# A change to a kernel

A Trainium2 kernel in raw Bass. Each change is traced through the code before it is run; then its result is given, and at the end why.

## The inputs

From the reference program:

~~~python
D_MODEL = 1024
BATCH = 1
SEQ = 256
DEPTH = 2
EPS = 1e-6
D_MIX = D_MODEL
LRU_WIDTH = D_MIX // 2
LRU_BLOCKS = 8
LRU_BLOCK_W = LRU_WIDTH // LRU_BLOCKS
LRU_C = 8.0
CONV_W = 4
N_HEADS = 8
QK_NOPE = 64
QK_ROPE = 32
V_HEAD = 64
Q_LORA = 256
KV_LORA = 128
ROPE_THETA = 10000.0
Q_BLOCK = 128
IN_SPLITS = (LRU_WIDTH, 2 * LRU_WIDTH, 2 * LRU_WIDTH + Q_LORA,
             2 * LRU_WIDTH + Q_LORA + KV_LORA)
IN_COLS = 2 * LRU_WIDTH + Q_LORA + KV_LORA + QK_ROPE
D_FF_DENSE = 2816
N_EXPERTS = 8
TOP_K = 2
D_FF_EXPERT = 1792
N_DENSE = (DEPTH + 1) // 2
N_MOE = DEPTH // 2
kernel_name = "hymba_rglru_mla_moe_trunk"
_drawn_inputs = setup_inputs
def setup_inputs(seed: int = 0) -> dict:
    key = jax.random.key(seed)
    ks = jax.random.split(key, 32)
    f32 = jnp.float32
    def nrm(k, shape, fan_in):
        return jax.random.normal(k, shape, f32) * (fan_in ** -0.5)
    def gain(k, shape):
        return 1.0 + 0.02 * jax.random.normal(k, shape, f32)
    def bias(k, shape):
        return 0.02 * jax.random.normal(k, shape, f32)
    u = jax.random.uniform(ks[10], (DEPTH, LRU_WIDTH), f32, minval=0.9, maxval=0.999)
    a0 = u ** (1.0 / LRU_C)
    lru_lambda = jnp.log(a0) - jnp.log1p(-a0)
    return {
        "x": jax.random.normal(ks[0], (BATCH, SEQ, D_MODEL), f32),
        "positions": jnp.broadcast_to(jnp.arange(SEQ, dtype=jnp.int32), (BATCH, SEQ)),
        "norm_mix": gain(ks[1], (DEPTH, D_MODEL)),
        "w_in": nrm(ks[2], (DEPTH, D_MODEL, IN_COLS), D_MODEL),
        "conv_w": nrm(ks[3], (DEPTH, CONV_W, LRU_WIDTH), CONV_W),
        "conv_b": bias(ks[4], (DEPTH, LRU_WIDTH)),
        "lru_wa": nrm(ks[5], (DEPTH, LRU_BLOCKS, LRU_BLOCK_W, LRU_BLOCK_W), LRU_BLOCK_W),
        "lru_ba": bias(ks[6], (DEPTH, LRU_BLOCKS, LRU_BLOCK_W)),
        "lru_wx": nrm(ks[7], (DEPTH, LRU_BLOCKS, LRU_BLOCK_W, LRU_BLOCK_W), LRU_BLOCK_W),
        "lru_bx": bias(ks[8], (DEPTH, LRU_BLOCKS, LRU_BLOCK_W)),
        "lru_lambda": lru_lambda,
        "q_norm": gain(ks[11], (DEPTH, Q_LORA)),
        "w_uq": nrm(ks[12], (DEPTH, Q_LORA, N_HEADS * (QK_NOPE + QK_ROPE)), Q_LORA),
        "kv_norm": gain(ks[13], (DEPTH, KV_LORA)),
        "w_ukv": nrm(ks[14], (DEPTH, KV_LORA, N_HEADS * (QK_NOPE + V_HEAD)), KV_LORA),
        "w_out": nrm(ks[15], (DEPTH, D_MIX, D_MODEL), D_MIX),
        "norm_ffn": gain(ks[16], (DEPTH, D_MODEL)),
        "dense_w_gate": nrm(ks[17], (N_DENSE, D_MODEL, D_FF_DENSE), D_MODEL),
        "dense_w_up": nrm(ks[18], (N_DENSE, D_MODEL, D_FF_DENSE), D_MODEL),
        "dense_w_down": nrm(ks[19], (N_DENSE, D_FF_DENSE, D_MODEL), D_FF_DENSE),
        "router_w": nrm(ks[20], (N_MOE, D_MODEL, N_EXPERTS), D_MODEL),
        "expert_w_gate": nrm(ks[21], (N_MOE, N_EXPERTS, D_MODEL, D_FF_EXPERT), D_MODEL),
        "expert_w_up": nrm(ks[22], (N_MOE, N_EXPERTS, D_MODEL, D_FF_EXPERT), D_MODEL),
        "expert_w_down": nrm(ks[23], (N_MOE, N_EXPERTS, D_FF_EXPERT, D_MODEL), D_FF_EXPERT),
        "norm_final": gain(ks[24], (D_MODEL,)),
    }
def setup_inputs(seed=0):
    import zlib
    import numpy as np
    out = dict(_drawn_inputs(seed))
    spreads = {}
    factors = {'lru_ba': 21.452, 'lru_bx': 8.0, 'q_norm': 5.045, 'kv_norm': 3.364, 'norm_final': 8.116}
    for name, (base, spread) in spreads.items():
        noise = np.random.default_rng([zlib.crc32(name.encode()), seed]).standard_normal(out[name].shape)
        drawn = base * np.exp(spread * noise) if base else spread * noise
        out[name] = __import__('jax').numpy.asarray(drawn.astype(out[name].dtype))
    for name, factor in factors.items():
        out[name] = (out[name] * factor).astype(out[name].dtype)
    return out
~~~

## The kernel

This version passes the check below. Parts that the changes do not touch are left out, as marked.

~~~python
import math
from contextlib import ExitStack
import numpy as np
# ... lines 4 to 10 stand in the diff
AX = mybir.AxisListType.X
EPS = 1e-6
CONV_W = 4
N_HEADS = 8
QK_NOPE, QK_ROPE, V_HEAD = 64, 32, 64
QK = QK_NOPE + QK_ROPE
HALF = QK_ROPE // 2
ROPE_THETA = 10000.0
TOP_K = 2
LRU_C = 8.0
RAW = 7
SPLIT = 3
# ... lines 23 to 28 stand in the diff
    DEPTH, D, IN_COLS = w_in.shape
    SEQ = x.shape[1]
    NB = SEQ // P
    KT = D // P
    LW = conv_w.shape[2]
    LT = LW // P
    QL, KVL = w_uq.shape[1], w_ukv.shape[1]
    CT = (QL + KVL) // P
    ZT = IN_COLS - 2 * LW
    E = expert_w_gate.shape[1]
    DENSE_UNITS = dense_w_gate.shape[2] // FW
    UNITS = expert_w_gate.shape[3] // FW
# ... lines 41 to 43 left out
    assert NB == 2 and DEPTH == 2 and KT == 8 and LT == 4 and UNITS == 7 and SEQ == 256
# ... lines 45 to 63 left out
    with ctx:
        def sb(name, shape, dt=F32):
            return ctx.enter_context(nc.sbuf_tensor(name, shape, dt))
        def sem(name):
            return ctx.enter_context(nc.semaphore(name))
# ... lines 69 to 71 left out
        xs = sb("xs", [P, NB, D])
        xn = sb("xn", [P, NB, D])
        act_hi = sb("act_hi", [P, KT, SEQ], F32R)
        act_lo = sb("act_lo", [P, KT, SEQ], F32R)
# ... lines 76 to 89 left out
        vv = sb("vv", [P, NB, N_HEADS, V_HEAD])
        cn = tr[:, 0:CT, :].rearrange("p t n -> p (t n)").rearrange("p (b n) -> p b n", b=NB)
        qcat = xn[:, :, 0:N_HEADS * QK].rearrange("p b (h d) -> p b h d", h=N_HEADS)
# ... lines 93 to 99 left out
        ident = sb("ident", [P, P])
        mask = sb("mask", [P, 3 * P])
        rows = yg[0:102, 3, 0:P]
        prm = sb("prm", [P, 102])
        lru_c = sb("lru_c", [P, 4, DEPTH * LT])
# ... lines 105 to 117 left out
        mhalf = sb("mhalf", [P, 4])
        mx = sb("mx", [P, 2, 2])
        nmx = sb("nmx", [P, 2, 2])
        rs = sb("rs", [P, 2, 2])
        ri = sb("ri", [P, 2, 2])
        grow = xc[:, :, :].rearrange("p t n -> p (t n)")
        sg = yg[:, 0:2, :]
        hid = yg[:, 2:4, :]
# ... lines 126 to 144 stand in the diff
        rw = gg[:, 3, 0:KT * E]
        rw_hi, rw_lo = (w[:, 0, 1, 0:KT * E] for w in (sm_hi, sm_lo))
        lg, top, topi, topf = (gg[:, 2, 16 * k:16 * k + 16].rearrange("p (b e) -> p b e", b=NB) for k in range(4))
        topi = topi.bitcast(U32)
        oh = gg[:, 2, 64:64 + 2 * NB * E].rearrange("p (k b e) -> p k b e", k=2, b=NB)
        pick = gg[:, 3, 64:80].rearrange("p (b e) -> p b e", b=NB)
        gates, place = (gg[:, 3, 80 + NB * JOBS * k:80 + NB * JOBS * (k + 1)].rearrange("p (b e) -> p b e", b=NB) for k in range(2))
        i8 = sb("i8", [P, E])
# ... lines 153 to 157 left out
        bank = [ctx.enter_context(nc.psum_tensor(f"bank{i}", [P, 512], F32)) for i in range(8)]
        landed = [sem(f"landed{i}") for i in range(RAW)]
        hi_made, lo_made = sem("hi_made"), sem("lo_made")
        used = sem("used")
        x_in = [sem(f"x_in{b}") for b in range(NB)]
        rows_in, pos_in, rw_in, wout_s = sem("rows_in"), sem("pos_in"), sem("rw_in"), sem("stored")
        bd_in, grow_in = sem("bd_in"), sem("grow_in")
        bd_zero, consts = sem("bd_zero"), sem("consts")
        prm_t, prm_r = sem("prm_t"), sem("prm_r")
        lam_e, lru_r = sem("lam_e"), sem("lru_r")
        angle_r, trig_r = sem("angle_r"), sem("trig_r")
        ss_r, rstd_r, xn_v = sem("ss_r"), sem("rstd_r"), sem("xn_v")
        nT, nT_hi, nT_lo = sem("nT"), sem("nT_hi"), sem("nT_lo")
        xl_r, yg_r = sem("xl_r"), sem("yg_r")
        zss_r, zrstd_r, cn_r, kr_r, kr_c = sem("zss_r"), sem("zrstd_r"), sem("cn_r"), sem("kr_r"), sem("kr_c")
        cT, cT_hi, cT_lo = sem("cT"), sem("cT_hi"), sem("cT_lo")
        q_c, q_r, k_r, v_r = sem("q_c"), sem("q_r"), sem("k_r"), sem("v_r")
        xc_r, gate_p, gate_t = sem("xc_r"), sem("gate_p"), sem("gate_t")
        decay_r, a_r = sem("decay_r"), sem("a_r")
        sq_r, gin_r, gth_r, gg_r, iw_r = sem("sq_r"), sem("gin_r"), sem("gth_r"), sem("gg_r"), sem("iw_r")
        lru_o, lru_lo = sem("lru_o"), sem("lru_lo")
        qkT_p, qkT_r, s_p, s_r, p_r, pn_r, pT_p, pT_r, o_p, o_hi, o_lo = (
            sem("qkT_p"), sem("qkT_r"), sem("s_p"), sem("s_r"), sem("p_r"), sem("pn_r"), sem("pT_p"),
            sem("pT_r"), sem("o_p"), sem("o_hi"), sem("o_lo"))
        mix_r, first_rows = sem("mix_r"), sem("first_rows")
# ... lines 183 to 191 stand in the diff
        out_r = sem("out_r")
        a_ch, v_ch, g_ch = sem("scalar_step"), sem("vector_step"), sem("pool_step")
        def stepper(eng, s):
            n = [0]
            def step(*ins):
                n[0] += 1
                ins[-1].then_inc(s, 1)
                eng.wait_ge(s, n[0])
# ... lines 200 to 210 left out
        def mix_sources(l):
# ... lines 212 to 216 left out
            yield w_ukv.shape[2], KVL // P, by_tile(w_ukv[l])
            for k in range(0, KT, 2):
                yield D, 2, wout[:, k:k + 2, :]
        def load_ffn(eng, order, first, gate, up, down, i=0, pairs=True):
            g, u = by_tile(gate), by_tile(up)
            d = down.rearrange("(s p j) n -> s j p n" if pairs else "(s j p) n -> s j p n", p=P, j=2)
            for c, (kind, s, k) in enumerate(order):
                r = raw[:, raw_slot(first, c), :]
                eng.wait_ge(lo_made, nth(first, c, i) - RAW + 1)
                if kind == "gu":
                    dst = r.rearrange("p (k w n) -> p k w n", k=4, w=2)
                    for w, src in enumerate((g, u)):
                        eng.dma_start(dst[:, :, w, :], src[:, 4 * k:4 * k + 4, s * FW:(s + 1) * FW]
                                      ).then_inc(landed[raw_slot(first, c)], 16)
                else:
                    for j in range(2):
                        h = slice(j * CHUNK // 2, (j + 1) * CHUNK // 2)
# ... lines 234 to 281 left out
        def act_dense_ops(act, gu_done):
# ... lines 283 to 285 left out
            def split(s):
                act.wait_ge(hid_r, s + 1)
                act.activation(two(sm_hi[:, s % SLOTS]), two(hid), ACT.Copy).then_inc(hT_hi, 1)
            return finish, split
        def vec_dense_ops(dve):
# ... lines 291 to 295 left out
            def split(s):
                dve.wait_ge(hT_hi, s + 1)
                dve.tensor_tensor(two(sm_lo[:, s % SLOTS]), two(hid), two(sm_hi[:, s % SLOTS]).bitcast(F32),
                                  ALU.subtract).then_inc(hT_lo, 1)
            return finish, split
        def act_unit_ops(act, u0, t0, gu_done):
# ... lines 302 to 304 left out
            def turned(s):
                act.wait_ge(hT_p, t0 + s + 1)
                act.activation(sm_hi[:, s % SLOTS, 0, :], bank[6 + s % 2][:, 0:FW], ACT.Copy).then_inc(hT_hi, 1)
            return finish, turned
        def vec_unit_ops(dve, u0):
# ... lines 310 to 312 left out
            def turned(s):
                dve.wait_ge(hT_hi, u0 + s + 1)
                dve.tensor_tensor(sm_lo[:, s % SLOTS, 0, :], bank[6 + s % 2][:, 0:FW],
                                  sm_hi[:, s % SLOTS, 0, :].bitcast(F32), ALU.subtract).then_inc(hT_lo, 1)
# ... lines 317 to 319 left out
        def _(sp):
            for b in range(NB):
                sp.dma_start(xs[:, b, :], x[0, b * P:(b + 1) * P, :]).then_inc(x_in[b], 16)
            def load_mix(l, c0, c1):
                first = FIRST["mix", l]
                for c, (wd, k, src) in tuple(enumerate(mix_sources(l)))[c0:c1]:
# ... lines 326 to 329 left out
                    for j in range(2):
                        ks, ns = ((slice(j * k // 2, (j + 1) * k // 2), slice(0, wd)) if k > 1 else
                                  (slice(0, 1), slice(j * wd // 2, (j + 1) * wd // 2)))
                        sp.dma_start(dst[:, ks, ns], src[:, ks, ns]).then_inc(landed[s], 16)
            def load_gates(l):
                for w, src in enumerate((lru_wa, lru_wx)):
# ... lines 336 to 340 left out
            for v in (norm_mix.rearrange("l (k p) -> (l k) p", p=P),
                      norm_ffn.rearrange("l (k p) -> (l k) p", p=P),
# ... lines 343 to 349 left out
                sp.dma_start(rows[r0:r0 + v.shape[0], :], v).then_inc(rows_in, 16)
                r0 += v.shape[0]
# ... lines 352 to 367 left out
            sp.wait_ge(jobs_r, 1)
# ... lines 369 to 373 left out
            for b in range(NB):
                sp.wait_ge(out_r, b + 1)
                sp.dma_start(out[0, b * P:(b + 1) * P, :], xn[:, b, :]).then_inc(wout_s, 16)
            sp.wait_ge(wout_s, 16 * NB)
        @block.gpsimd
        def _(pool):
# ... lines 380 to 382 left out
            for j in range(HALF):
                pool.memset(inv[:, j:j + 1], float(np.float32(1.0) / np.float32(ROPE_THETA) ** np.float32(j / HALF)))
            pool.memset(xl[:, :, 0:CONV_W - 1], 0.0)
            step(pool.memset(ident[:], 0.0))
            pool.affine_select(out=ident[:], in_=ident[:], compare_op=ALU.not_equal, fill=1.0, base=0,
# ... lines 388 to 392 left out
            pool.iota(i8[:], pattern=[[1, E]], base=0, channel_multiplier=0,
                      allow_small_or_imprecise_dtypes=True).then_inc(consts, 1)
            def rms(k):
                for b in range(NB):
                    pool.wait_ge(ss_r, NB * k + b + 1)
                    step(pool.tensor_scalar(mean[:, b:b + 1], ssq[:, b:b + 1], 1.0 / D, EPS, ALU.mult, ALU.add))
                    pool.tensor_tensor(rstd[:, b:b + 1], mean[:, b:b + 1], mhalf[:, 0:1], ALU.pow).then_inc(rstd_r, 1)
            for l in range(DEPTH):
                rms(2 * l)
                pool.wait_ge(zss_r, l + 1)
                for w, n in enumerate((QL, KVL)):
# ... lines 404 to 416 left out
                pool.wait_ge(xc_r, l + 1)
                step(pool.tensor_scalar(tb[:], tb[:], 1.0, 1.0, ALU.mult, ALU.add))
                pool.tensor_tensor(tb[:], tb[:], xc[:], ALU.mult).then_inc(iw_r, 1)
                pool.wait_ge(gth_r, l + 1)
                step(pool.tensor_scalar(gg[:], gg[:], 1.0, 1.0, ALU.mult, ALU.add))
                pool.tensor_tensor(gg[:], gg[:], yg[:], ALU.mult).then_inc(gg_r, 1)
                pool.wait_ge(lru_o, l + 1)
                step(pool.tensor_copy(act_hi[:, 0:LT, :], ts[:]))
# ... lines 425 to 431 stand in the diff
                    pool.memset(ones, 1.0)
# ... lines 433 to 446 stand in the diff
            step = stepper(act, a_ch)
            def hi(first, c, width=CHUNK, i=0):
                act.wait_ge(landed[raw_slot(first, c)], 32 * raw_turn(first, c, i))
                if isinstance(i, int) and i == 0 and first + c < SPLIT:
                    pass
                else:
                    act.wait_ge(used, nth(first, c, i) - SPLIT + 1)
                act.activation(w_hi[:, split_slot(first, c), 0:width], raw[:, raw_slot(first, c), 0:width],
                               ACT.Copy).then_inc(hi_made, 1)
            def squares(ready):
                for b in range(NB):
                    act.wait_ge(*ready(b))
                    act.activation(xn[:, b, :], xs[:, b, :], ACT.Square, accum_out=ssq[:, b:b + 1]).then_inc(ss_r, 1)
            def norm(k, ready):
                squares(ready)
            def norm_split(k, gain0):
                for j in range(4):
                    act.wait_ge(nT, 4 * k + j + 1)
                    for t in range(2):
                        kt = 2 * j + t
                        ins = act.activation(act_hi[:, kt, :], bank[4 - 4 * (k % 2) + j][:, t * SEQ:(t + 1) * SEQ], ACT.Copy,
                                             scale=prm[:, gain0 + kt:gain0 + kt + 1])
                    ins.then_inc(nT_hi, 1)
            for l in range(DEPTH):
# ... lines 471 to 479 left out
                norm_split(2 * l, l * KT)
                if l == 0:
                    hi(first, 1, 4 * ZT)
                    act.activation(lru_c[:, 0, :], prm[:, 88:96], ACT.Exp, scale=-1.0).then_inc(lam_e, 1)
# ... lines 484 to 496 left out
                for j in range(2):
                    ins = act.activation(xl[:, 2 * j:2 * j + 2, CONV_W - 1:],
                                         bank[4 + j][:].rearrange("p (t n) -> p t n", t=2), ACT.Copy)
                ins.then_inc(xl_r, 1)
                act.wait_ge(cT, l + 1)
                for t in range(CT):
                    g = 96 + 2 * l + t if t < QL // P else 100 + l
                    ins = act.activation(c_hi[:, t, :], bank[2 + t // 2][:, (t % 2) * SEQ:(t % 2 + 1) * SEQ], ACT.Copy,
                                         scale=prm[:, g:g + 1])
# ... lines 506 to 508 left out
                hi(first, 7, KVL // P * w_ukv.shape[2])
# ... lines 510 to 512 left out
                for t in range(LT):
                    c = l * LT + t
                    ins = act.activation(ta[:, t, :], bank[t // 2][:, (t % 2) * SEQ:(t % 2 + 1) * SEQ], ACT.Tanh,
                                         scale=0.5, bias=lru_c[:, 1, c:c + 1])
                step(ins)
                for t in range(LT):
                    c = l * LT + t
                    ins = act.activation(tr[:, t, :], ta[:, t, :], ACT.Tanh, scale=lru_c[:, 0, c:c + 1],
# ... lines 521 to 523 left out
                for j in range(2):
                    ins = act.activation(yg[:, 2 * j:2 * j + 2, :], bank[6 + j][:].rearrange("p (t n) -> p t n", t=2), ACT.Copy)
                ins.then_inc(yg_r, 1)
                act.wait_ge(gate_p, 2 * l + 2)
                for t in range(LT):
                    c = l * LT + t
                    ins = act.activation(tb[:, t, :], bank[2 + t // 2][:, (t % 2) * SEQ:(t % 2 + 1) * SEQ], ACT.Tanh,
                                         scale=0.5, bias=lru_c[:, 2, c:c + 1])
                ins.then_inc(gate_t, 1)
                act.wait_ge(decay_r, l + 1)
                act.activation(ts[:], tr[:], ACT.Sqrt, scale=-1.0).then_inc(sq_r, 1)
                def gelu():
                    act.wait_ge(gin_r, l + 1)
                    act.activation(gg[:], gg[:], ACT.Tanh, scale=math.sqrt(2.0 / math.pi)).then_inc(gth_r, 1)
                def recurrence():
                    for t in range(LT):
                        c = l * LT + t
                        ins = act.activation(ta[:, t, :], ta[:, t, :], ACT.Exp, scale=lru_c[:, 3, c:c + 1],
                                             bias=lru_c[:, 3, c:c + 1])
                    ins.then_inc(a_r, 1)
                def qk_turn(h):
# ... lines 545 to 548 left out
                    act.activation(qkT[:, h % 2, :], bank[h % 2][0:QK, :], ACT.Copy).then_inc(qkT_r, 1)
                def exps(h):
                    n = N_HEADS * l + h
                    act.wait_ge(s_r, n + 1)
                    for j, (c0, c1) in enumerate(((0, P), (P, 3 * P))):
                        ins = act.activation(pr[:, h % 2, c0:c1], pr[:, h % 2, c0:c1], ACT.Exp, scale=SCALE,
                                             bias=nmx[:, h % 2, j:j + 1], accum_out=rs[:, h % 2, j:j + 1])
                    ins.then_inc(p_r, 1)
                def p_turn(h):
# ... lines 558 to 561 left out
                    act.activation(pT[:, h % 2, :], bank[4 + h % 2][:, 0:3 * P], ACT.Copy).then_inc(pT_r, 1)
                def o_split(g):
                    act.wait_ge(o_p, N_HEADS * l + 4 * g + 4)
                    act.activation(act_hi[:, LT + 2 * g:LT + 2 * g + 2, :],
                                   bank[6 + g][:].rearrange("p (t n) -> p t n", t=2), ACT.Copy).then_inc(o_hi, 1)
# ... lines 567 to 582 left out
                hi(first, 11)
                f0 = EXPERT0 if l else FIRST["dense", 0]
                hi(f0, 0)
                hi(f0, 1)
                norm(2 * l + 1, lambda b: (mix_r, NB * l + b + 1))
                if l == 0:
                    norm_split(1, 16)
                    dense(act_dense_ops(act, lambda s: nth(f0, DENSE_ORDER.index(("gu", s, 1))) + 1), lambda c: hi(f0, c))
# ... lines 591 to 616 stand in the diff
                    act.activation(y_hi[:, 512 * k:512 * k + 512], bank[2 + k][:], ACT.Copy).then_inc(yg_hi, 1)
            def matrix(j):
                act.wait_ge(sT_p, j + 1)
                if not isinstance(j, int):
                    act.wait_ge(sc_p, j)
                act.activation(sel_t[:], bank[7][:, 0:NB * P].rearrange("p (b n) -> p b n", b=NB),
                               ACT.Copy).then_inc(sT_r, 1)
            def job(i, more):
# ... lines 625 to 633 left out
            act.wait_ge(jobs_r, 1)
# ... lines 635 to 641 left out
        def _(dve):
            step = stepper(dve, v_ch)
            def lo(first, c, width=CHUNK, i=0):
                s = split_slot(first, c)
                dve.wait_ge(hi_made, nth(first, c, i) + 1)
                dve.tensor_tensor(w_lo[:, s, 0:width], raw[:, raw_slot(first, c), 0:width],
                                  w_hi[:, s, 0:width].bitcast(F32), ALU.subtract).then_inc(lo_made, 1)
            def norm(k):
                for b in range(NB):
                    dve.wait_ge(rstd_r, NB * k + b + 1)
                    dve.tensor_scalar(xn[:, b, :], xs[:, b, :], rstd[:, b:b + 1], None, ALU.mult).then_inc(xn_v, 1)
            def norm_split(k, gain0):
                for j in range(4):
                    dve.wait_ge(nT_hi, 4 * k + j + 1)
                    for t in range(2):
                        kt = 2 * j + t
                        ins = dve.scalar_tensor_tensor(out=act_lo[:, kt, :], in0=bank[4 - 4 * (k % 2) + j][:, t * SEQ:(t + 1) * SEQ],
                                                       scalar=prm[:, gain0 + kt:gain0 + kt + 1],
                                                       in1=act_hi[:, kt, :].bitcast(F32), op0=ALU.mult, op1=ALU.subtract)
                    ins.then_inc(nT_lo, 1)
            dve.wait_ge(prm_t, 1)
            dve.tensor_copy(prm[:], bank[0][:, 0:102]).then_inc(prm_r, 1)
            def rope(dst, src, b, heads):
# ... lines 665 to 667 left out
                for j in range(2):
                    hs = slice(HALF * j, HALF * j + HALF)
# ... lines 670 to 672 left out
                dve.tensor_tensor(dst[:, :, 0:HALF], ra[:, :, 0:HALF], rb[:, :, HALF:], ALU.subtract)
                return dve.tensor_tensor(dst[:, :, HALF:], ra[:, :, HALF:], rb[:, :, 0:HALF], ALU.add)
            for l in range(DEPTH):
                first = FIRST["mix", l]
                norm(2 * l)
                if l == 0:
                    dve.wait_ge(pos_in, 16)
                    step(dve.tensor_copy(pos_f[:], pos_i[:]))
                    dve.wait_ge(consts, 1)
# ... lines 682 to 690 left out
                    c2 = float(np.float32(2 * math.pi - c1))
# ... lines 692 to 699 left out
                norm_split(2 * l, l * KT)
                if l == 0:
                    lo(first, 1, 4 * ZT)
                    dve.wait_ge(prm_r, 1)
                    dve.tensor_scalar(lru_c[:, 1:3, :], prm[:, 72:88].rearrange("p (w c) -> p w c", w=2), 0.5, None, ALU.mult)
# ... lines 705 to 722 left out
                def conv(j):
                    for t in range(LT):
                        w = 32 + (l * CONV_W + j) * LT + t
                        src = xl[:, t, j:j + SEQ]
                        if j == CONV_W - 1:
                            cb = 64 + l * LT + t
                            ins = dve.tensor_scalar(xc[:, t, :], src, prm[:, w:w + 1], prm[:, cb:cb + 1], ALU.mult, ALU.add)
                        else:
                            ins = dve.scalar_tensor_tensor(out=xc[:, t, :], in0=src, scalar=prm[:, w:w + 1], in1=xc[:, t, :],
# ... lines 732 to 740 left out
                for t in range(CT):
                    g = 96 + 2 * l + t if t < QL // P else 100 + l
                    ins = dve.scalar_tensor_tensor(out=c_lo[:, t, :], in0=bank[2 + t // 2][:, (t % 2) * SEQ:(t % 2 + 1) * SEQ],
                                                   scalar=prm[:, g:g + 1], in1=c_hi[:, t, :].bitcast(F32),
                                                   op0=ALU.mult, op1=ALU.subtract)
# ... lines 746 to 750 left out
                lo(first, 7, KVL // P * w_ukv.shape[2])
# ... lines 752 to 782 left out
                for part, made in ((0, k_r), (1, v_r)):
                    for b in range(NB):
                        for j in range(2):
                            src = bank[4 + 2 * j + b][:].rearrange("p (h d) -> p h d", h=4)
                            hs = slice(4 * j, 4 * j + 4)
# ... lines 788 to 792 left out
                def mask_max(h):
# ... lines 794 to 797 left out
                    for j, (c0, c1) in enumerate(((0, P), (P, 3 * P))):
# ... lines 799 to 802 left out
                def normalise(h):
# ... lines 804 to 806 left out
                    for j, (c0, c1) in enumerate(((0, P), (P, 3 * P))):
                        ins = dve.tensor_scalar(pr[:, h % 2, c0:c1], pr[:, h % 2, c0:c1], ri[:, h % 2, j:j + 1], None, ALU.mult)
                    ins.then_inc(pn_r, 1)
                def o_split(g):
                    dve.wait_ge(o_hi, 2 * l + g + 1)
                    a = slice(LT + 2 * g, LT + 2 * g + 2)
                    dve.tensor_tensor(act_lo[:, a, :], bank[6 + g][:].rearrange("p (t n) -> p t n", t=2),
                                      act_hi[:, a, :].bitcast(F32), ALU.subtract).then_inc(o_lo, 1)
# ... lines 815 to 839 left out
                if l == 0:
                    norm_split(1, 16)
                    dense(vec_dense_ops(dve), lambda c: lo(f0, c))
                    lo(FIRST["mix", 1], 0, 4 * ZT)
                    lo(FIRST["mix", 1], 1, 4 * ZT)
                    dve.wait_ge(first_rows, 2)
                    for b in range(NB):
                        if b:
                            dve.wait_ge(used, FIRST["mix", 1])
                        for j in range(2):
                            ins = dve.tensor_tensor(xs[:, b, 512 * j:512 * j + 512], xs[:, b, 512 * j:512 * j + 512], bank[2 * b + j][:], ALU.add)
# ... lines 851 to 856 stand in the diff
            dve.wait_ge(lg_p, 2)
            step(dve.tensor_copy(lg, bank[7][:, 0:NB * E].rearrange("p (b e) -> p b e", b=NB)))
            for b in range(NB):
                ins = dve.max(top[:, b, :], lg[:, b, :])
            step(ins)
            dve.tensor_tensor(dif[:].unsqueeze(2), top[:, :, 0:1], top[:, :, 1:2], ALU.subtract).then_inc(lg_r, 1)
            for b in range(NB):
                ins = dve.max_index(topi[:, b, :], top[:, b, :], lg[:, b, :])
            step(ins)
            step(dve.tensor_copy(topf, topi))
            for b in range(NB):
                for k in range(TOP_K):
# ... lines 869 to 877 stand in the diff
            step(dve.tensor_scalar(tw[:, 0, :], tw[:, 0, :], 0.5, 0.5, ALU.mult, ALU.add))
            for b in range(NB):
                ins = dve.tensor_scalar(gates[:, b, 0:E], oh[:, 0, b, :], tw[:, 0, b:b + 1], None, ALU.mult)
            step(ins)
            for b in range(NB):
                ins = dve.scalar_tensor_tensor(out=gates[:, b, 0:E], in0=oh[:, 1, b, :], scalar=tw[:, 1, b:b + 1], in1=gates[:, b, 0:E],
                                               op0=ALU.mult, op1=ALU.add)
            step(ins)
            dve.wait_ge(place_p, 1)
            over, upto = (jb[:, k, :] for k in range(2))
            dve.tensor_scalar(over, bank[7][:, NB * E:(NB + 1) * E], P + 0.5, None, ALU.is_gt).then_inc(sc_r, NB)
            step(dve.scalar_tensor_tensor(out=place[:, :, 0:E], in0=bank[7][:, 0:NB * E].rearrange("p (b e) -> p b e", b=NB),
                                          scalar=1.0, in1=pick, op0=ALU.add, op1=ALU.mult))
            step(dve.tensor_scalar(place[:, :, 0:E], place[:, :, 0:E], -1.0, None, ALU.add))
            def matrix(j):
                if not isinstance(j, int):
                    dve.wait_ge(sT_p, j)
                for b in range(NB):
                    ins = dve.tensor_copy(cur[:, 0, b:b + 1], place[:, b, bass.ds(j, 1)])
# ... lines 897 to 916 stand in the diff
                    w = slice(512 * k, 512 * k + 512)
                    dve.wait_ge(yg_hi, 2 * i + k + 1)
                    dve.tensor_tensor(y_lo[:, w], bank[2 + k][:], y_hi[:, w].bitcast(F32), ALU.subtract).then_inc(yg_lo, 1)
            def token_gates(i):
                for b in range(NB):
                    ins = dve.tensor_copy(cur[:, 1, b:b + 1], gates[:, b, bass.ds(i, 1)])
                ins.then_inc(gate_r, 1)
                dve.wait_ge(gate_r, i + 1)
            def add(i, b):
                dve.wait_ge(sc_p, i + 1)
                for j in range(2):
                    w = slice(512 * j, 512 * j + 512)
                    ins = dve.scalar_tensor_tensor(out=xs[:, b, w], in0=bank[2 * b + j][:], scalar=cur[:, 1, b:b + 1],
# ... lines 930 to 943 left out
            step(dve.tensor_tensor_scan(upto, over, over, 0.0, ALU.add, ALU.max))
            for j in range(MORE):
                ins = dve.scalar_tensor_tensor(out=hit[j], in0=upto, scalar=float(j + 1), in1=over, op0=ALU.is_equal, op1=ALU.mult)
# ... lines 947 to 952 left out
            dve.tensor_copy(jobs[:], jf[:]).then_inc(jobs_r, 1)
# ... lines 954 to 962 left out
            step(dve.tensor_scalar(place[:, :, E:E + MORE], place[:, :, E:E + MORE], -1.0, None, ALU.add))
            job_start(vec_unit_ops(dve, DENSE_U), lambda c: lo(EXPERT0, c) if c > 2 else None, lambda: None,
                      lambda: None, lambda: None)
            last = dve.value_load(jobs[0:1, 0:1], min_val=E - 1, max_val=E - 1 + MORE)
            with dve.Fori(0, last) as i:
                job(i, True)
            job(last, False)
# ... lines 970 to 976 stand in the diff
                                         op0=ALU.mult, op1=ALU.mult).then_inc(out_r, 1)
        @block.tensor
        def _(pe):
            def chunk(first, c, i=0):
                pe.wait_ge(lo_made, nth(first, c, i) + 1)
                return split_slot(first, c)
            def three(o, a_h, a_l, b_h, b_l, start, stop, **k):
# ... lines 984 to 986 left out
            def dense_gate_up(s):
                if s >= 2:
                    pe.wait_ge(hid_r, s - 1)
                for k in range(2):
                    c = DENSE_ORDER.index(("gu", s, k))
                    sl = chunk(FIRST["dense", 0], c)
                    for kk in range(4):
# ... lines 994 to 996 left out
                        for w in range(2):
                            for j in range(2):
                                o = bank[4 + 2 * (s % 2) + w][:, j * SEQ:(j + 1) * SEQ]
                                m = slice((2 * kk + w) * FW + j * P, (2 * kk + w) * FW + (j + 1) * P)
                                ins = three(o, w_hi[:, sl, m], w_lo[:, sl, m], act_hi[:, kt, :], act_lo[:, kt, :],
                                            start=(kt == 0 and j == 0), stop=(kt == KT - 1), skip_group_check=True)
                    ins.then_inc(used, 1)
            def dense_down(s):
                sl = chunk(FIRST["dense", 0], DENSE_ORDER.index(("down", s, 0)))
                pe.wait_ge(hT_lo, s + 1)
                for b in range(NB):
                    for j in range(2):
                        m = slice(b * P, (b + 1) * P)
                        for n in range(2):
                            w = slice(j * D + 512 * n, j * D + 512 * (n + 1))
# ... lines 1012 to 1017 left out
            def expert_products(u0, i):
                def gate_up(s):
                    if s != 1:
                        pe.wait_ge(hid_r, u0 + max(s - 1, 0))
                    for k in range(2):
                        sl = chunk(EXPERT0, EXPERT_ORDER.index(("gu", s, k)), i)
                        for kk in range(4):
                            kt = 4 * k + kk
                            n = slice(kk * 2 * FW, (kk + 1) * 2 * FW)
                            ins = three(bank[4 + s % 2][:], act_hi[:, kt, 0:P], act_lo[:, kt, 0:P], w_hi[:, sl, n], w_lo[:, sl, n],
                                        start=(kt == 0), stop=(kt == KT - 1))
                        ins.then_inc(used, 1)
                def turn(s):
# ... lines 1031 to 1034 left out
                    for j in range(2):
                        ins = pe.transpose(bank[6 + s % 2][:, j * P:(j + 1) * P], h[:, j, :], ident[:])
                    ins.then_inc(hT_p, 1)
                def down(s):
                    sl = chunk(EXPERT0, EXPERT_ORDER.index(("down", s, 0)), i)
                    pe.wait_ge(hT_lo, u0 + s + 1)
                    for j in range(2):
                        m = slice(j * P, (j + 1) * P)
                        for n in range(2):
                            w = slice(j * D + 512 * n, j * D + 512 * (n + 1))
# ... lines 1045 to 1049 left out
            def norm_turn(k):
                for b in range(NB):
                    pe.wait_ge(xn_v, NB * k + b + 1)
                    for kt in range(KT):
                        c = (kt % 2) * SEQ + b * P
                        ins = pe.transpose(bank[4 - 4 * (k % 2) + kt // 2][:, c:c + P], xn[:, b, kt * P:(kt + 1) * P], ident[:])
                        if b and kt % 2:
                            ins.then_inc(nT, 1)
            pe.wait_ge(consts, 1)
            pe.wait_ge(rows_in, 16 * 9)
            pe.transpose(bank[0][:, 0:102], rows, ident[0:102, 0:102]).then_inc(prm_t, 1)
            pe.wait_ge(prm_r, 1)
            for l in range(DEPTH):
                first = FIRST["mix", l]
                norm_turn(2 * l)
                for k in range(2):
# ... lines 1066 to 1068 left out
                    for kk in range(4):
# ... lines 1070 to 1072 left out
                        for b in range(NB):
                            m = slice(b * P, (b + 1) * P)
                            ins = three(bank[b][:, 0:ZT], act_hi[:, kt, m], act_lo[:, kt, m], wh[:, kk, :], wl[:, kk, :],
                                        start=(kt == 0), stop=(kt == KT - 1))
                    ins.then_inc(used, 1)
                def wide_product(chunks, banks):
                    for c, k in chunks:
# ... lines 1080 to 1082 left out
                        for kk in range(4):
                            kt = 4 * k + kk
                            for t in range(LT):
                                o = bank[banks + t // 2][:, (t % 2) * SEQ:(t % 2 + 1) * SEQ]
                                m = slice(t * P, (t + 1) * P)
                                ins = three(o, wh[:, kk, m], wl[:, kk, m], act_hi[:, kt, :], act_lo[:, kt, :],
                                            start=(kt == 0 and t % 2 == 0), stop=(kt == KT - 1), skip_group_check=True)
# ... lines 1090 to 1093 left out
                for t in range(CT):
                    for b in range(NB):
                        c = (t % 2) * SEQ + b * P
                        ins = pe.transpose(bank[2 + t // 2][:, c:c + P], cn[:, b, t * P:(t + 1) * P], ident[:])
# ... lines 1098 to 1105 left out
                for b in range(NB):
                    m = slice(b * P, (b + 1) * P)
                    for j in range(2):
                        n = slice(j * 4 * QK, (j + 1) * 4 * QK)
# ... lines 1110 to 1127 left out
                for b in range(NB):
                    m = slice(b * P, (b + 1) * P)
                    for j in range(2):
                        n = slice(j * 512, (j + 1) * 512)
# ... lines 1132 to 1134 left out
                def qk_turn(h):
# ... lines 1136 to 1138 left out
                    for b in range(NB):
                        pe.transpose(bank[h % 2][0:QK, b * P:(b + 1) * P], qcat[:, b, h, :], ident[:])
                    for b in range(NB):
                        ins = pe.transpose(bank[h % 2][0:QK, SEQ + b * P:SEQ + (b + 1) * P], kcat[:, b, h, :], ident[:])
# ... lines 1143 to 1151 left out
                def p_turn(h):
# ... lines 1153 to 1156 left out
                    for src, dst in ((0, 0), (P, P), (2 * P, 2 * P)):
                        ins = pe.transpose(bank[4 + h % 2][:, dst:dst + P], pr[:, h % 2, src:src + P], ident[:])
                    ins.then_inc(pT_p, 1)
                def values(h):
                    n = N_HEADS * l + h
                    pe.wait_ge(pT_r, n + 1)
                    r = slice((h % 2) * V_HEAD, (h % 2 + 1) * V_HEAD)
# ... lines 1164 to 1171 left out
                def out_product(c):
                    s = chunk(first, 8 + c)
                    for b in range(NB):
                        for kk in range(2):
                            kt = 2 * c + kk
                            for j in range(2):
                                m, n = slice(b * P, (b + 1) * P), slice(kk * D + 512 * j, kk * D + 512 * (j + 1))
                                ins = three(bank[2 * b + j][:], act_hi[:, kt, m], act_lo[:, kt, m], w_hi[:, s, n], w_lo[:, s, n],
                                            start=(kt == 0), stop=(kt == KT - 1))
# ... lines 1181 to 1212 left out
            pe.wait_ge(rw_r, 1)
            for kt in range(KT):
                if kt % 2 == 0:
                    pe.wait_ge(nT_lo, 4 * 3 + kt // 2 + 1)
                n = slice(kt * E, (kt + 1) * E)
                ins = three(bank[6][0:E, 0:SEQ], rw_hi[:, n], rw_lo[:, n], act_hi[:, kt, :], act_lo[:, kt, :],
                            start=(kt == 0), stop=(kt == KT - 1))
            ins.then_inc(lg_p, 1)
            pe.wait_ge(lgT_r, 1)
            for b in range(NB):
                ins = pe.transpose(bank[7][:, b * E:(b + 1) * E], lgT[:, b * P:(b + 1) * P], ident[0:E, 0:E])
            ins.then_inc(lg_p, 1)
            pe.wait_ge(pick_r, 1)
            pe.wait_ge(consts, 2)
            pe.matmul(bank[7][:, 0:E], before, pick[:, 0, :], start=True, stop=True)
            pe.matmul(bank[7][:, E:2 * E], before, pick[:, 1, :], start=True, stop=False)
            pe.matmul(bank[7][:, E:2 * E], ones, pick[:, 0, :], start=False, stop=True)
            for b in range(NB):
                ins = pe.matmul(bank[7][:, 2 * E:3 * E], ones, pick[:, b, :], start=(b == 0), stop=(b == NB - 1))
            ins.then_inc(place_p, 1)
            def products(j):
                return expert_products(DENSE_U + UNITS * j, j)
# ... lines 1235 to 1248 stand in the diff
                for j in range(2):
                    pe.wait_ge(yg_lo, 2 * i + j + 1)
                    w = slice(512 * j, 512 * (j + 1))
                    for b in range(NB):
                        pe.matmul(bank[2 * b + j][:], sel_t[:, b, :], y_lo[:, w], start=True, stop=False)
                        ins = pe.matmul(bank[2 * b + j][:], sel_t[:, b, :], y_hi[:, w], start=False, stop=True)
                ins.then_inc(sc_p, 1)
            def job_begin(j):
                gate_up, turn, down = products(j)
                pe.wait_ge(xT_lo, j + 1)
# ... lines 1259 to 1265 stand in the diff
                gate_up, turn, down = products(i)
                for s in range(2, UNITS):
                    gate_up(s)
                    if s == 2:
                        pe.wait_ge(sT_r, i + 1)
                    turn(s - 1)
                    if s == 2:
                        pe.wait_ge(sc_r, NB * i + 1)
                    down(s - 2)
                if more:
                    gather(i + 1)
                turn(UNITS - 1)
                down(UNITS - 2)
                down(UNITS - 1)
                if more:
# ... lines 1281 to 1286 stand in the diff
            with pe.Fori(0, last) as i:
                job(i, True)
            job(last, False)
_INS = ['x', 'positions', 'norm_mix', 'w_in', 'conv_w', 'conv_b', 'lru_wa', 'lru_ba', 'lru_wx', 'lru_bx',
        'lru_lambda', 'q_norm', 'w_uq', 'kv_norm', 'w_ukv', 'w_out', 'norm_ffn', 'dense_w_gate',
        'dense_w_up', 'dense_w_down', 'router_w', 'expert_w_gate', 'expert_w_up', 'expert_w_down',
        'norm_final']
def kernel(**inputs):
# ... lines 1295 to 1298 left out
    for name in _INS:
        a = np.ascontiguousarray(inputs[name])
        arrays[f"in_{name}"] = a
        args.append(nc.dram_tensor(f"in_{name}", a.shape, mybir.dt.from_np(a.dtype), kind="ExternalInput").ap())
    out = nc.dram_tensor("out_x", inputs["x"].shape, F32, kind="ExternalOutput").ap()
    trunk(nc, *args, out)
    return _run(nc, [arrays], core_ids=[0]).results[0]["out_x"]
~~~

## The check

Each version is built for the chip and then run in the instruction-level simulator with its race detector on. The run must end, and the outputs must be finite and agree with the reference within bounds. A version can fail by a data race, a semaphore race, a deadlock, NaN or inf, wrong values, a read of memory that it has not written, or a refusal by the build. The simulator fills memory that was never written with NaN and refuses most reads of bytes that still belong to an earlier tile. The race detector takes semaphore waits and drains, with what follows from them, as order. Queue order serves between TensorE's matmuls and transposes, except in the row-tile case below; on another engine it does not order a compute instruction's write after an earlier compute instruction's read, whatever the distance. It also counts as data races, when nothing orders them, two engines on one PSUM bank and 32-partition quadrant, reads included; two matmuls from different row tiles of one tiling mode into one bank and quadrant; and two Pool instructions in which different Q7 cores both read or both write the same 16 partitions, the cores being counted from each operand's start partition. A wait on an engine's compute instruction covers its earlier compute instructions. Most reads of SBUF or PSUM bytes last written under another tensor's name are refused, padding included.

## Change 1, to the kernel above

~~~diff
--- before.py
+++ after.py
@@ -4,7 +4,7 @@
 import concourse.bass as bass
 from concourse import mybir
 P = 128
-BF16 = mybir.dt.bfloat16
+F16 = mybir.dt.float16
 F32, F32R, I32, U32 = mybir.dt.float32, mybir.dt.float32r, mybir.dt.int32, mybir.dt.uint32
 ALU = mybir.AluOpType
 ACT = mybir.ActivationFunctionType
@@ -23,6 +23,7 @@
 CHUNK = 2048
 FW = 256
 MASKED = -1e30
+LIFT = 4096.0
 def trunk(nc, x, positions, norm_mix, w_in, conv_w, conv_b, lru_wa, lru_ba, lru_wx, lru_bx,
           lru_lambda, q_norm, w_uq, kv_norm, w_ukv, w_out, norm_ffn, dense_w_gate, dense_w_up,
           dense_w_down, router_w, expert_w_gate, expert_w_up, expert_w_down, norm_final, out):
@@ -126,19 +127,20 @@
         expert_at = [mixer_base]
         def over(name, shape, dt=F32R):
             at = (expert_at[0] + 31) // 32 * 32
-            expert_at[0] = at + (2 if dt == BF16 else 4) * int(np.prod(shape[1:]))
+            expert_at[0] = at + (2 if dt == F16 else 4) * int(np.prod(shape[1:]))
             assert expert_at[0] <= mixer_end
             return nc.alloc_sbuf_tensor_at(name, shape, dt, offset=at)
         y_hi, y_lo = over("y_hi", [P, D]), over("y_lo", [P, D])
         sel_t = over("sel_t", [P, NB, P])
-        xg = [over(f"xg{k}", [P, NB, D], BF16) for k in range(3)]
-        sel = over("sel", [P, NB, P], BF16)
-        xgain = over("xgain", [P, NB, D], F32)
+        xg = [over(f"xg{k}", [P, NB, D], F16) for k in range(2)]
+        sel = over("sel", [P, NB, P], F16)
+        sel_low = over("sel_low", [P, NB, P], F16)
+        left = over("left", [P, NB, D], F32)
         wide = over("wide", [P, 2, MORE, NB, E], F32)
         lgT = nc.alloc_sbuf_tensor_at("lgT", [E, SEQ], F32, offset=(expert_at[0] + 31) // 32 * 32)
         expert_at[0] = (expert_at[0] + 31) // 32 * 32 + 4 * SEQ
         cur = over("cur", [P, 2, NB], F32)
-        ident_b = over("ident_b", [P, P], BF16)
+        ident_h = over("ident_h", [P, P], F16)
         before = gg[:, 0, 0:P]
         ones = gg[:, 0, P:2 * P]
         slot = gg[:, 1, 0:P]
@@ -183,9 +185,9 @@
         sg_r, hid_r, hT_p, hT_hi, hT_lo = (
             sem("sg_r"), sem("hid_r"), sem("hT_p"), sem("hT_hi"), sem("hT_lo"))
         y_r = sem("y_r")
-        rw_h, rw_r, lg_p, lg_r, tw_r, pick_r, place_p, jobs_r, xg_r, lgT_r = (
+        rw_h, rw_r, lg_p, lg_r, tw_r, pick_r, place_p, jobs_r, lgT_r = (
             sem("rw_h"), sem("rw_r"), sem("lg_p"), sem("lg_r"), sem("tw_r"), sem("pick_r"),
-            sem("place_p"), sem("jobs_r"), sem("xg_r"), sem("lgT_r"))
+            sem("place_p"), sem("jobs_r"), sem("lgT_r"))
         sel_r, xT_p, xT_hi, xT_lo, sT_p, sT_r, yg_hi, yg_lo, sc_p, sc_r, xg_a, xg_v, cur_r, gate_r = (
             sem("sel_r"), sem("xT_p"), sem("xT_hi"), sem("xT_lo"), sem("sT_p"), sem("sT_r"),
             sem("yg_hi"), sem("yg_lo"), sem("sc_p"), sem("sc_r"), sem("xg_a"), sem("xg_v"), sem("cur_r"), sem("gate_r"))
@@ -425,7 +427,7 @@
                 pool.tensor_tensor(act_lo[:, 0:LT, :], ts[:], act_hi[:, 0:LT, :].bitcast(F32), ALU.subtract).then_inc(lru_lo, 1)
                 if l == DEPTH - 1:
                     pool.dma_start(rw.rearrange("p (k e) -> p k e", k=KT), router_w[0].rearrange("(k p) e -> p k e", p=P)).then_inc(rw_in, 16)
-                    pool.dma_start(grow, norm_ffn[1].partition_broadcast(P)).then_inc(grow_in, 16)
+                    pool.dma_start(grow, norm_final.partition_broadcast(P)).then_inc(grow_in, 16)
                     step(pool.memset(before, 1.0))
                     pool.affine_select(out=before, in_=before, compare_op=ALU.is_gt, fill=0.0, base=0,
                                        pattern=[[1, P]], channel_multiplier=-1)
@@ -433,14 +435,8 @@
                     pool.iota(slot, pattern=[[1, P]], base=0, channel_multiplier=0,
                               allow_small_or_imprecise_dtypes=True).then_inc(consts, 1)
                 rms(2 * l + 1)
-            pool.wait_ge(grow_in, 16)
-            for b in range(NB):
-                pool.wait_ge(xn_v, NB * (2 * DEPTH - 1) + b + 1)
-                if b == 0:
-                    pool.tensor_copy(ident_b[:], ident[:])
-                pool.tensor_tensor(xgain[:, b, :], xn[:, b, :], grow, ALU.mult).then_inc(xg_r, 1)
-            pool.wait_ge(xg_r, NB)
-            pool.dma_start(grow, norm_final.partition_broadcast(P)).then_inc(grow_in, 16)
+            pool.wait_ge(xn_v, NB * 3 + 1)
+            pool.tensor_copy(ident_h[:], ident[:]).then_inc(consts, 1)
             rms(2 * DEPTH)
         @block.scalar
         def _(act):
@@ -591,26 +587,26 @@
                 else:
                     act.wait_ge(rw_in, 16)
                     act.activation(rw_hi, rw, ACT.Copy).then_inc(rw_h, 1)
+                    for b in range(NB):
+                        act.wait_ge(xn_v, NB * 3 + b + 1)
+                        act.activation(xg[0][:, b, :], xn[:, b, :], ACT.Copy).then_inc(xg_a, 1)
                     norm_split(3, 24)
                     hi(EXPERT0, 2)
                     act.wait_ge(lg_r, 1)
                     act.activation(tw[:, 0, :], dif[:], ACT.Tanh, scale=0.5).then_inc(tw_r, 1)
-                    for k in range(2):
-                        for b in range(NB):
-                            if k:
-                                act.wait_ge(xg_v, b + 1)
-                            else:
-                                act.wait_ge(xg_r, b + 1)
-                            act.activation(xg[k][:, b, :], xgain[:, b, :], ACT.Copy).then_inc(xg_a, 1)
+                    for b in range(NB):
+                        act.wait_ge(xg_v, b + 1)
+                        act.activation(xg[1][:, b, :], left[:, b, :], ACT.Copy, scale=LIFT).then_inc(xg_a, 1)
             def unit_ops(j):
                 return act_unit_ops(act, DENSE_U + UNITS * j, UNITS * j,
                                     lambda s: nth(EXPERT0, EXPERT_ORDER.index(("gu", s, 1)), j) + 1)
             def gathered(j):
                 act.wait_ge(xT_p, j + 1)
-                for k in range(2):
-                    ins = act.activation(act_hi[:, 4 * k:4 * k + 4, 0:P],
-                                         bank[k][:].rearrange("p (k n) -> p k n", k=4), ACT.Copy)
-                ins.then_inc(xT_hi, 1)
+                for kt in range(KT):
+                    ins = act.activation(act_hi[:, kt, 0:P], bank[kt // 4][:, (kt % 4) * P:(kt % 4 + 1) * P], ACT.Copy,
+                                         scale=prm[:, 24 + kt:25 + kt])
+                    if kt % 4 == 3:
+                        ins.then_inc(xT_hi, 1)
             def outputs(i):
                 act.wait_ge(used, nth(EXPERT0, PER_JOB, i))
                 for k in range(2):
@@ -851,6 +847,9 @@
                         ins.then_inc(y_r, 1)
             dve.wait_ge(rw_h, 1)
             dve.tensor_tensor(rw_lo, rw, rw_hi.bitcast(F32), ALU.subtract).then_inc(rw_r, 1)
+            for b in range(NB):
+                dve.wait_ge(xg_a, b + 1)
+                dve.tensor_tensor(left[:, b, :], xn[:, b, :], xg[0][:, b, :], ALU.subtract).then_inc(xg_v, 1)
             norm_split(3, 24)
             dve.wait_ge(lg_p, 1)
             dve.tensor_copy(lgT[:], bank[6][0:E, 0:SEQ]).then_inc(lgT_r, 1)
@@ -869,9 +868,6 @@
                     ins = dve.tensor_scalar(oh[:, k, b, :], i8[:], topf[:, b, k:k + 1], None, ALU.is_equal)
             step(ins)
             dve.tensor_tensor(pick, oh[:, 0], oh[:, 1], ALU.add).then_inc(pick_r, 1)
-            for b in range(NB):
-                dve.wait_ge(xg_a, b + 1)
-                dve.tensor_tensor(xgain[:, b, :], xgain[:, b, :], xg[0][:, b, :], ALU.subtract).then_inc(xg_v, 1)
             dve.wait_ge(tw_r, 1)
             dve.tensor_scalar(tw[:, 1, :], tw[:, 0, :], -0.5, 0.5, ALU.mult, ALU.add).then_inc(tw_r, 1)
             dve.wait_ge(tw_r, 2)
@@ -897,20 +893,19 @@
                 ins.then_inc(cur_r, 1)
                 dve.wait_ge(cur_r, j + 1)
                 for b in range(NB):
-                    ins = dve.tensor_scalar(sel[:, b, :], slot, cur[:, 0, b:b + 1], None, ALU.is_equal)
+                    dve.tensor_scalar(sel[:, b, :], slot, cur[:, 0, b:b + 1], None, ALU.is_equal)
+                    ins = dve.tensor_scalar(sel_low[:, b, :], slot, cur[:, 0, b:b + 1], 1.0 / LIFT, ALU.is_equal, ALU.mult)
                 ins.then_inc(sel_r, 1)
             dve.wait_ge(consts, 2)
             matrix(0)
-            for b in range(NB):
-                dve.wait_ge(xg_a, NB + b + 1)
-                dve.tensor_tensor(xg[2][:, b, :], xgain[:, b, :], xg[1][:, b, :], ALU.subtract).then_inc(xg_v, 1)
             lo(EXPERT0, 2)
             def gathered(j):
-                dve.wait_ge(xT_hi, j + 1)
-                for k in range(2):
-                    a = slice(4 * k, 4 * k + 4)
-                    ins = dve.tensor_tensor(act_lo[:, a, 0:P], bank[k][:].rearrange("p (k n) -> p k n", k=4),
-                                            act_hi[:, a, 0:P].bitcast(F32), ALU.subtract)
+                for kt in range(KT):
+                    if kt % 4 == 0:
+                        dve.wait_ge(xT_hi, 2 * j + kt // 4 + 1)
+                    ins = dve.scalar_tensor_tensor(out=act_lo[:, kt, 0:P], in0=bank[kt // 4][:, (kt % 4) * P:(kt % 4 + 1) * P],
+                                                   scalar=prm[:, 24 + kt:25 + kt], in1=act_hi[:, kt, 0:P].bitcast(F32),
+                                                   op0=ALU.mult, op1=ALU.subtract)
                 ins.then_inc(xT_lo, 1)
             def outputs(i):
                 for k in range(2):
@@ -970,7 +965,7 @@
             outputs_and_gates(last)
             for b in range(NB):
                 add(last, b)
-            dve.wait_ge(grow_in, 32)
+            dve.wait_ge(grow_in, 16)
             for b in range(NB):
                 dve.wait_ge(rstd_r, NB * 2 * DEPTH + b + 1)
                 dve.scalar_tensor_tensor(out=xn[:, b, :], in0=xs[:, b, :], scalar=rstd[:, b:b + 1], in1=grow,
@@ -1235,14 +1230,14 @@
             def gather(j):
                 pe.wait_ge(sel_r, j + 1)
                 pe.wait_ge(sc_r, NB * j if not isinstance(j, int) else NB)
-                for k in range(3):
+                for k, s in enumerate((sel, sel_low)):
                     if isinstance(j, int):
-                        pe.wait_ge(*((xg_a, NB), (xg_a, 2 * NB), (xg_v, 2 * NB))[k])
+                        pe.wait_ge(xg_a, NB * (k + 1))
                     for kt in range(KT):
                         f = slice(kt * P, (kt + 1) * P)
                         for b in range(NB):
-                            ins = pe.matmul(bank[kt // 4][:, (kt % 4) * P:(kt % 4 + 1) * P], xg[k][:, b, f], sel[:, b, :],
-                                            start=(k == 0 and b == 0 and kt % 4 == 0), stop=(k == 2 and b == NB - 1),
+                            ins = pe.matmul(bank[kt // 4][:, (kt % 4) * P:(kt % 4 + 1) * P], xg[k][:, b, f], s[:, b, :],
+                                            start=(k == 0 and b == 0 and kt % 4 == 0), stop=(k == 1 and b == NB - 1),
                                             skip_group_check=True)
                 ins.then_inc(xT_p, 1)
             def scatter(i):
@@ -1259,7 +1254,7 @@
                 gate_up(0)
                 gate_up(1)
                 for b in range(NB):
-                    ins = pe.matmul(bank[7][:, b * P:(b + 1) * P], sel[:, b, :], ident_b[:], start=True, stop=True)
+                    ins = pe.matmul(bank[7][:, b * P:(b + 1) * P], sel[:, b, :], ident_h[:], start=True, stop=True)
                 ins.then_inc(sT_p, 1)
                 turn(0)
             def job(i, more):
@@ -1281,6 +1276,7 @@
                     job_begin(i + 1)
                 scatter(i)
             gather(0)
+            pe.wait_ge(consts, 3)
             job_begin(0)
             pe.wait_ge(jobs_r, 1)
             last = pe.value_load(jobs[0:1, 0:1], min_val=E - 1, max_val=E - 1 + MORE)
~~~

### Trace

1. The hunks, in order.
 - `BF16` becomes `F16`; `LIFT = 4096.0` is added.
 - Expert overlay: `xg` goes from three tiles to two, `sel_low` is new, `xgain` becomes `left`, `ident_b` becomes `ident_h`.
 - `xg_r` is dropped.
 - Pool: `grow` is loaded once, with `norm_final`. The `xgain` products are gone. `ident_h` is copied and raises `consts`.
 - ScalarE: `xg[0]` comes from `xn` before `norm_split(3)`, and `xg[1]` from `left` times 4096. `gathered` runs per `kt` with `prm[:, 24+kt]` and raises `xT_hi` twice.
 - VectorE: `left` is made before `norm_split(3)`; the old subtractions are removed; `sel_low` is made in `matrix`; `gathered` is rewritten; the final `grow_in` wait is 16.
 - TensorE: `gather` has two passes; `ident_h` is used for `sT`; `consts` is awaited at 3.

2. Space. Per partition, `xg` falls from 3 × 4096 to 2 × 4096 bytes, `sel_low` adds 2 × 128 × 2 = 512, and `left` keeps 8192. The net is 3584 bytes less. Every later overlay tensor moves down, so the overlay stays inside its former range and `assert expert_at[0] <= mixer_end` still holds.

3. Do the earlier writes hit mixer buffers still in use? `xg[0]` is now written right after `act.wait_ge(xn_v, NB * 3 + b + 1)`, that is 7 and 8. `xn_v` 7 comes from the VectorE norm, which waited `rstd_r` from Pool, which waited `ss_r` from ScalarE, which waited `mix_r`, raised after the output product. Each wait covers that engine's earlier instructions, so attention, LRU and out-product accesses precede it, ScalarE's own reads included. `left` is written after `xg_a` and inherits that chain. The exact mixer layout is in left-out lines, but the chain covers all mixer work.

4. `xn` as source. VectorE writes `xn` in norm(3) and reads it again for `left`. The Trainium skill's VectorE page says the DRAIN does not make a same-engine read after write safe. Here `dve.wait_ge(xg_a, b + 1)` stands between, and ScalarE raises `xg_a` only after seeing `xn_v` 7 + b. That closes the read. The next writer of `xn` is the final Square, behind the last `add` on VectorE, which follows `left` and, through `xT_hi`, ScalarE's copies.

5. Counts of `xg_a` and `xg_v`. `xg_a` 1 and 2 come from the first copies, 3 and 4 from the lifted ones. The lifted ones follow `lg_r`, which VectorE raises after both `left` instructions. Could increment 3 stand in for 2 at VectorE's wait? No: `lg_r` comes after that wait has passed. `xg_v` goes to 1 and 2, and ScalarE waits for 1 and 2. TensorE waits `NB * (k + 1)`, 2 then 4, matching the totals. The former wait for `xg_v` 4 is gone together with `xg[2]`.

6. Deadlock question, since copies were put in front of `norm_split(3)`. ScalarE raises `rw_h`, waits `xn_v` 7 and 8, copies, then enters its split. VectorE passes `rw_h`, waits `xg_a` 1 and 2, makes `left`, then waits `nT_hi`. TensorE's transposes need only `xn_v`. After its tanh, ScalarE waits `xg_v`, already raised. No cycle appears.

7. `grow`. The only load raises `grow_in` to 16, and VectorE's final wait is 16. The load stands where the previous load of the same buffer stood, with the same preceding waits. The old program already kept `norm_final` there through the expert phase, so no printed expert write overlaps it. The removed Pool reads of `grow` took their `grow_in` wait with them.

8. `ident_h` and `consts`. `consts` becomes 1 at the `i8` iota, 2 at the `slot` iota, 3 at the copy. Between 2 and 3 lie `rms(3)`, whose `step` waits order Pool's earlier instructions, and the wait for `xn_v` 7. The waits at 2 therefore cannot be filled out of turn. `pe.wait_ge(consts, 3)` precedes `job_begin(0)`, whose `sT` matmul is the first reader; it is needed, as `xg_a` no longer comes through Pool.

9. `sel_low`. `tensor_scalar` takes a pointer scalar and an immediate with two operations. It writes 0 or 2^-12, a normal fp16 number. The `sel_r` increment sits on the last `sel_low`, so it covers both tiles. For job i+1, `dve.wait_ge(sT_p, j)` waits until sT of job i, which TensorE issues after gather(i); a wait on it covers the earlier reads of `sel_low`.

10. Gather. Both matmul operands are fp16 and the output is an fp32 PSUM bank. `start` is set at k=0, b=0, kt%4=0 only, so the bank's bits clear once. Columns of kt%4=1..3 overwrite first and then add, and k=1 adds everywhere. That agrees with the skill's PSUM page: one `first_mm` per bank, disjoint columns. Banks 0 and 1 were last read in `norm_split(3)`. VectorE's part precedes `sel_r`, and ScalarE's precedes it through `nT_hi`.

11. `gathered`, job 0: ScalarE waits `xT_p` 1, reads bank 0 for kt 0..3, raises `xT_hi` to 1, reads bank 1 for kt 4..7, raises it to 2. VectorE waits 1 before bank 0 and 2 before bank 1. Could the two engines meet in a bank? While VectorE is in bank 0, ScalarE is in bank 1 or finished. For job 1 the waits are 3 and 4; for the last job j they are 2j+1 and 2j+2. `xT_lo` is raised after kt=7, so `job_begin` at j+1 sees both halves and both engines done, and scatter into banks 0..3 follows it. Rewriting `act_hi` follows `xT_p`, which covers the previous job's gate and up products.

12. Values. `rows` begins with 16 norm_mix rows, then 16 norm_ffn rows, so columns 24..31 are layer 1, and `norm_split(3, 24)` uses the same ones. Gather output has features on partitions, so a `[P,1]` scale is the proper gain. `xg[0]` keeps 11 bits and `xg[1]` about 11 more. The remainder is at most about 2^-11 of the value; a normalised entry is at most 32, so the lifted remainder stays far below the fp16 limit. 4096 × 2^-12 cancels exactly. About 22 bits are kept; the router does not use this path.

13. Remaining names: the printed lines leave no use of `xgain`, `xg_r`, `ident_b` or `xg[2]`. `lgT` is still wholly written before the logits transpose.

14. Weighing: no fault was found. The riskiest new access is VectorE reading bank 0 while ScalarE is still in `gathered`; the per-bank `xT_hi` increment with `2 * j + kt // 4 + 1` closes it. Next comes the early write of `xg[0]` over mixer bytes, closed by `act.wait_ge(xn_v, NB * 3 + b + 1)`. The forecast is a pass.

Verdict before the run: it passes the check (chance of passing: 89 in 100).

### Result

The version passed the check.

## Why change 1 passed

A near version read memory that it had not written, or went out of bounds:

~~~text
RuntimeError: Attempt to read data for sbuf tensor vv (id: 24) accessed memory that's potentially conflicting with
  - ident_h_60 (line 132, 
~~~

From that version to this one:

~~~diff
--- before.py
+++ after.py
@@ -428,5 +428,4 @@
                 if l == DEPTH - 1:
                     pool.dma_start(rw.rearrange("p (k e) -> p k e", k=KT), router_w[0].rearrange("(k p) e -> p k e", p=P)).then_inc(rw_in, 16)
-                    pool.tensor_copy(ident_h[:], ident[:])
                     pool.dma_start(grow, norm_final.partition_broadcast(P)).then_inc(grow_in, 16)
                     step(pool.memset(before, 1.0))
@@ -437,4 +436,6 @@
                               allow_small_or_imprecise_dtypes=True).then_inc(consts, 1)
                 rms(2 * l + 1)
+            pool.wait_ge(xn_v, NB * 3 + 1)
+            pool.tensor_copy(ident_h[:], ident[:]).then_inc(consts, 1)
             rms(2 * DEPTH)
         @block.scalar
@@ -1276,4 +1277,5 @@
                 scatter(i)
             gather(0)
+            pe.wait_ge(consts, 3)
             job_begin(0)
             pe.wait_ge(jobs_r, 1)
~~~

The place where it could most easily have broken is the early write of overlay tiles placed over mixer buffers. `ident_h` is allocated at a fixed offset inside the mixer range. The near version's message names `vv`, the attention value tile, read where `ident_h` had been written. There Pool issued `pool.tensor_copy(ident_h[:], ident[:])` right after the layer-1 LRU split, its last wait on another engine being `pool.wait_ge(lru_o, l + 1)`; nothing printed there waits for the attention products that read `vv`.

In the passing version the copy follows `pool.wait_ge(xn_v, NB * 3 + 1)`, value 7. That value comes from the second norm of layer 1, behind `rstd_r`, `ss_r` and `mix_r`, hence behind the output product and the attention reads before it. Moving the copy off the earlier place means `consts` must report it: the third increment and `pe.wait_ge(consts, 3)` order it before the `sT` matmul in `job_begin(0)`.

The deciding rule is the check's, that most reads of bytes last written under another tensor's name are refused; the message shows it enforced. The same early write could also spoil `vv` on a chip (not run).

The trace in hindsight. The forecast was right. Step 3 decided it for the overlay writes in general, by tracing `xn_v` 7 back to `mix_r`; step 8 covered `ident_h` itself, with the count of three on `consts`. Step 8 used the `xn_v` 7 wait only to order increments, and step 3 named only `xg[0]` and `left`; the same chain protects `ident_h`, though neither step says so outright. Step 3 rested on left-out lines for the mixer layout and the `mix_r` producer, and step 7 on left-out lines for other uses of `grow`. The pass settles the doubt about the layout for the simulated run.

To carry over. When a tile placed at a fixed offset over older buffers gets a new or moved first write, check that the writer waits on something behind the last read of those buffers, and that the reader waits on the writer.
